# A change to a kernel

A Trainium2 kernel in Tile for eight cores. Each change is traced through the code before it is run; then its result is given, and at the end why.

## The inputs

From the reference program:

~~~python
D_MODEL = 1024
BATCH = 1
SEQ = 512
DEPTH = 2
N_ATTN_HEADS = 8
HEAD_DIM = 64
ATTN_WIDTH = N_ATTN_HEADS * HEAD_DIM
LRU_WIDTH = D_MODEL // 2
LRU_BLOCKS = 8
LRU_BLOCK = LRU_WIDTH // LRU_BLOCKS
LRU_CONV = 4
LRU_C = 8.0
CONV_WIDTH = D_MODEL // 2
CONV_KERNEL = 31
MOBA_BLOCK = 256
MOBA_TOPK = 3
MOBA_QCHUNK = 64
IDX_HEADS = 8
IDX_DIM = 64
DSA_TOPK_MAX = 256
DSA_QCHUNK = 128
REL_BUCKETS = 32
REL_MAX_EXACT = REL_BUCKETS // 2
REL_MAX_DIST = 128
D_FF = 2816
EPS = 1e-6
NEG = -1e30
EVEN_SPLITS = (LRU_WIDTH, LRU_WIDTH, ATTN_WIDTH, ATTN_WIDTH, ATTN_WIDTH)
ODD_SPLITS = (2 * CONV_WIDTH, ATTN_WIDTH, ATTN_WIDTH, ATTN_WIDTH, IDX_HEADS * IDX_DIM, IDX_DIM, IDX_HEADS)
kernel_name = 'hybrid_rglru_moba_conformer_dsa_macaron'
~~~

## The kernel

This version passes the check below. Parts that the changes do not touch are left out, as marked.

~~~python
import math
import numpy as np
import concourse.bass as bass
from concourse import mybir
dt = mybir.dt
Act = mybir.ActivationFunctionType
Alu = mybir.AluOpType
AX = mybir.AxisListType
GROUPS = [list(range(8))]
EIGHT = ("core_a", "core_b", "hbm")
EPS = 1e-6
NEG = -1e30
SEQ = 512
NCH = 2
N = SEQ // NCH
NB = N // 128
NT = N // 8
HG = 128 // NT
NG = 8 // HG
FB = [(0, 128), (128, 128), (256, 96)]
RS = 256.0
# ... lines 22 to 37 left out
def kernel(tc, ins, outs):
    nc = tc.nc
    V, S, G, PE, SY = nc.vector, nc.scalar, nc.gpsimd, nc.tensor, nc.sync
    out = outs[0]
    f32, f16, bf = dt.float32, dt.float16, dt.bfloat16
    pid = nc.partition_id()
# ... lines 44 to 49 left out
    oh_t = nc.inline_tensor(oh.astype(ml_dtypes.bfloat16), "tbl_onehot")
# ... lines 51 to 58 left out
    tp_t = nc.inline_tensor(tp.reshape(8 * NCH * 2 * NT, 1), "tbl_pos")
# ... lines 60 to 70 left out
    mt_t = nc.inline_tensor(mt, "tbl_misc")
    es_t = nc.inline_tensor(es.reshape(8, NG * 128), "tbl_hsel")
    from contextlib import ExitStack
    with ExitStack() as ctx:
        wp = ctx.enter_context(tc.sbuf_pool(name="wp", bufs=1))
        sp = ctx.enter_context(tc.sbuf_pool(name="sp", bufs=1))
# ... lines 77 to 80 left out
        pd = ctx.enter_context(tc.psum_pool(name="pd", bufs=2))
        ps_ = ctx.enter_context(tc.psum_pool(name="ps", bufs=2))
        def t32(shape, d=f32):
            return p32.tile(shape, d, name="t32")
        def tb(shape, d=f32):
            return ts.tile(shape, d, name="tb", bufs=3)
        def t16(shape, d=f16):
            return p16.tile(shape, d, name="t16")
# ... lines 89 to 91 left out
            return pd.tile([128, 512], f32, name="dn")
        def smps():
            return ps_.tile([128, 512], f32, name="sm")
        xo = [sp.tile([NT, 1024], bf, name="xo%d" % c) for c in range(NCH)]
        eyef = wp.tile([128, 128], f32, name="eyef")
        gst = wp.tile([48, 128], bf, name="gst")
        xr8 = ins["x"][0].rearrange("(a r p) f -> a (r p) f", r=8, p=16)
        for c in range(NCH):
            SY.dma_start(out=xo[c][:], in_=xr8[c * NB:(c + 1) * NB, bass.ds(pid * 16, 16), :])
        S.dma_start(out=eyef[:], in_=eye_t[:, :])
# ... lines 102 to 191 stand in the diff
        gT16 = wp.tile([128, 48], f32, name="gT16")
        vT = wp.tile([128, 64], f32, name="vT")
        T = wp.tile([128, 512], bf, name="T")
        dwd = wp.tile([128, 16, 64], f16, name="dwd")
        cmask = [wp.tile([2 * NT, 256], bf, name="cmask%d" % c) for c in range(NCH)]
        cl = wp.tile([64, 4], f32, name="cl")
        nb = wp.tile([64, 2], f32, name="nb")
        ncl = wp.tile([64, 2], f32, name="ncl")
        qg = {nm: wp.tile([128, 1], f32, name="qg" + nm) for nm in ("evqk", "odqk")}
        xT = [wp.tile([128, 8, NT], f32, name="xT%d" % c) for c in range(NCH)]
        def lnexp_set():
            S.preload_act_table_set("natural_log_exp_and_others")
        def tanh_set():
            S.preload_act_table_set("exp_and_others")
        def gcol(which, layer, t=None):
            o = which * 16 + layer * 8
            return (t or gT16)[:, o:o + 8]
        def vcol(nm, lo=0, hi=64, off=0):
            return vT[lo:hi, row[nm] + off:row[nm] + off + 1]
        def newton(o, i, P, F, lo=0, scale=1.0, eps=EPS):
            x = ts.tile([128, F], f32, name="nwx")[lo:lo + P, :]
            t = ts.tile([128, F], f32, name="nwt")[lo:lo + P, :]
            V.tensor_scalar(out=x, in0=i, scalar1=scale, scalar2=eps, op0=Alu.mult, op1=Alu.add)
            ti = t.bitcast(dt.int32)
            V.tensor_scalar(out=ti, in0=x.bitcast(dt.int32), scalar1=1, scalar2=None, op0=Alu.arith_shift_right)
            V.tensor_scalar(out=o.bitcast(dt.int32), in0=ti, scalar1=-1.0, scalar2=float(0x5f3759df), op0=Alu.mult, op1=Alu.add)
            for _ in range(2):
# ... lines 219 to 224 stand in the diff
                for o, i, kind, pat in sends:
                    inc += cc.remote_dma_broadcast_einops(o, i, remote_sem=cc.sems[0], **{kind: pat})
                cc.wait_inc(cc.sems[0], inc, acquire=[dst])
        class St:
            pass
        st = [St() for _ in range(NCH)]
# ... lines 231 to 233 left out
        def rview(t, lo=0, hi=128):
            return t[lo:hi].rearrange("q r (a p) -> q a r p", p=16)
        def tok(ap):
            return ap.rearrange("q (a r p) -> q a r p", a=NB, p=16)
        progs = [[] for _ in range(NCH)]
        def seg(c, name, fn, pe=0.0, dve=0.0, lat=0.3, need=()):
# ... lines 240 to 245 stand in the diff
            V.tensor_copy(eyeh[:], eyef[:])
            p = smps()
            PE.matmul(p[:, 0:48], gst[:], eyeb[0:48, 0:48], start=True, stop=True)
            V.tensor_copy(gT[:], p[:, 0:48])
            V.tensor_scalar(out=gT16[:], in0=p[:, 0:48], scalar1=1.0 / 16, scalar2=None, op0=Alu.mult)
        def setup1():
            p = smps()
            PE.matmul(p[:, 0:64], vst[:], eyeb[0:64, 0:64], start=True, stop=True)
            V.tensor_copy(vT[:], p[:, 0:64])
            for nm in qg:
                V.tensor_copy(qg[nm][:], vT[:, row[nm]:row[nm] + 1])
                V.tensor_scalar(out=qg[nm][0:64, :], in0=qg[nm][0:64, :], scalar1=0.125, scalar2=None, op0=Alu.mult)
            lam = vcol("lam")
# ... lines 259 to 265 left out
            V.tensor_scalar(out=nb[:], in0=vT[0:64, row["rab"]:row["rab"] + 2], scalar1=0.5, scalar2=None, op0=Alu.mult)
# ... lines 267 to 285 left out
                G.tensor_scalar(out=dwd[:, j, :], in0=dbl, scalar1=vT[:, row["dw"] + j:row["dw"] + j + 1], scalar2=None, op0=Alu.mult)
        def x0(c):
# ... lines 288 to 291 left out
        def send_h(c, g, hl):
            s = st[c]
            x = xT[c]
            s.own = sp.tile([128, 2, 8, NT], f16, name="own%d" % c)
            s.hT = sp.tile([128, 8, 2, 8, NT], f16, name="hT%d" % c)
            gb = g.unsqueeze(2).to_broadcast([128, 8, NT])
            if hl:
                xg = t32([128, 8, NT])
                V.tensor_tensor(out=xg[:], in0=x[:], in1=gb, op=Alu.mult)
                S.activation(s.own[:, 0], xg[:], Act.Copy)
                V.tensor_tensor(out=s.own[:, 1], in0=xg[:], in1=s.own[:, 0], op=Alu.subtract)
                coll("h%d" % c, s.hT[:], [(s.hT[:].rearrange("p r l k t -> p r (l k t)"), s.own[:].rearrange("p l k t -> p (l k t)"), "repeat", "R p f -> S p R f")])
            else:
                V.tensor_tensor(out=s.own[:, 0], in0=x[:], in1=gb, op=Alu.mult)
# ... lines 306 to 319 stand in the diff
            s = st[c]
            wg, wu, wd = W[key]
            o, m = FB[mb]
            npass = 2 if first else 1
            if mb == 0:
                s.ah = sp.tile([128, 3, N], f16, name="ah%d" % c)
                if first:
                    s.al = sp.tile([128, 3, N], f16, name="al%d" % c)
            p = mmps()
            for j, wt in enumerate((wg, wu)):
                for kb in range(8):
                    for ip in range(npass):
                        PE.matmul(p[0:m, j * N:(j + 1) * N], wt[:, kb, o:o + m], hview(s.hT, ip, kb), start=(kb == 0 and ip == 0), stop=(kb == 7 and ip == npass - 1))
            pg, pu = p[0:m, 0:N], p[0:m, N:2 * N]
# ... lines 334 to 347 stand in the diff
            nl = 2 if first else 1
            part = sp.tile([128, 8, 2, 4, NT], f16, name="part%s%d" % ("" if hf == 0 else "b", c))
            rcv = sp.tile([128, 8, 2, 4, NT], f16, name="rcv%s%d" % ("A" if hf == 0 else "B", c))
            if hf == 0:
                s.rcv = []
            s.rcv.append(rcv)
            for pr in range(2):
                p = dnps()
                for f2 in range(2):
                    fb = hf * 4 + pr * 2 + f2
# ... lines 358 to 363 left out
                dst = part[:, :, 0, pr * 2:pr * 2 + 2, :].rearrange("q r f (a p) -> q (f a) r p", p=16)
# ... lines 365 to 373 left out
        def ffn_red(c, hf, first):
            s = st[c]
            nl = 2 if first else 1
            F = 4 * NT
            p = smps()
            for r in range(8):
                for l in range(nl):
                    PE.matmul(p[:, 0:F], eyeh[:], s.rcv[hf][:, r, l].rearrange("p k t -> p (k t)"), start=(r == 0 and l == 0), stop=(r == 7 and l == nl - 1))
            xf = xT[c][:, hf * 4:hf * 4 + 4, :]
            pv = p[:, 0:F].rearrange("q (k t) -> q k t", k=4)
            t = t32([128, 4, NT])
            V.scalar_tensor_tensor(out=t[:], in0=pv, scalar=0.5, in1=s.r[:].unsqueeze(1).to_broadcast([128, 4, NT]), op0=Alu.mult, op1=Alu.mult)
            V.tensor_tensor(out=xf, in0=t[:], in1=xf, op=Alu.add)
        def add_ffn(c, key, first, nxt):
# ... lines 388 to 394 stand in the diff
                seg(c, P + "r%d" % hf, lambda c=c, hf=hf: ffn_red(c, hf, first), pe=0.5 * k, dve=0.4, lat=0.2, need=(P + "d%d" % hf,))
            if nxt:
# ... lines 397 to 403 stand in the diff
            for kb in range(8):
                for ip in range(2):
                    PE.matmul(p[:, 0:N], w[:, kb, 0:128], hview(s.hT, ip, kb), start=(kb == 0 and ip == 0), stop=(kb == 7 and ip == 1))
            s.qkr = t32([128, N])
# ... lines 408 to 420 stand in the diff
                V.tensor_copy(rx[:].rearrange("p (h d) -> p h d", h=2), s.rq[:, 2 * b:2 * b + 2].unsqueeze(2).to_broadcast([128, 2, 64]))
                s.rx.append(rx)
        def qk_fin(c, gname, KA, KL):
            s = st[c]
            p = smps()
            for b in range(NB):
# ... lines 427 to 442 stand in the diff
            for kb in range(8):
                PE.matmul(p[0:64, 0:N], w[:, kb, o:o + 64], hview(s.hT, 0, kb), start=(kb == 0), stop=(kb == 7))
            s.vt = t16([64, N])
            V.tensor_tensor(out=tok(s.vt[:]), in0=tok(p[0:64, 0:N]), in1=rview(s.rT, 0, 64), op=Alu.mult)
        def v_tr(c, VV):
            s = st[c]
            p = smps()
            for a in range(NB):
                PE.matmul(p[:, a * 64:(a + 1) * 64], s.vt[:, a * 128:(a + 1) * 128], eyeh[0:64, 0:64], start=True, stop=True)
            S.activation(VV[:, c * NB:(c + 1) * NB, :].rearrange("p a d -> p (a d)"), p[:, 0:NB * 64], Act.Copy)
        def att_l(c, a, KA, KL, masked):
# ... lines 454 to 465 left out
            P = t16([128, 512])
# ... lines 467 to 471 left out
        def att_t(c, a):
# ... lines 473 to 475 left out
            P, D = s.att[a]
# ... lines 477 to 479 left out
            PT = t16([128, 512])
            h = max(128, kw // 2 // 128 * 128)
            V.tensor_copy(PT[:, 0:h], pt[:, 0:h])
            if kw > h:
                S.activation(PT[:, h:kw], pt[:, h:kw], Act.Copy)
            s.att[a] = PT
        def att_o(c, a, VV):
            s = st[c]
            i = c * NB + a
            po = smps()
# ... lines 490 to 499 stand in the diff
            w = W[key]
            for fb in range(8):
                for r in range(8):
                    PE.matmul(p[:, fb * NT:(fb + 1) * NT], w[:, r, fb * 128:(fb + 1) * 128], s.yr[:, r, :], start=(r == 0), stop=(r == 7))
            xf = xT[c][:].rearrange("p k t -> p (k t)")
            V.tensor_tensor(out=xf, in0=p[:, 0:8 * NT], in1=xf, op=Alu.add)
        m0 = St()
        def m0_init():
            m0.KA = sp.tile([128, 512], f16, name="KA")
            m0.KL = sp.tile([128, 512], f16, name="KL")
            V.memset(m0.KL[64:128, :], 0.0)
            m0.VV = sp.tile([128, 4, 64], f16, name="VV")
            m0.xrp = sp.tile([64, 3 + 512], f32, name="isc0")
            V.memset(m0.xrp[:, 0:3], 0.0)
            m0.H = sp.tile([128, 512], f32, name="isc1")
        def m0_xg(c):
# ... lines 516 to 521 stand in the diff
                PE.matmul(p[:, 0:N], w[:, kb, 192:320], hview(s.hT, 0, kb), start=(kb == 0), stop=(kb == 7))
            V.tensor_tensor(out=tok(m0.xrp[:, 3 + c * N:3 + (c + 1) * N]), in0=tok(p[0:64, 0:N]), in1=rview(s.rT, 0, 64), op=Alu.mult)
            s.ga = t32([128, N])
            V.tensor_tensor(out=tok(s.ga[64:128, :]), in0=tok(p[64:128, 0:N]), in1=rview(s.rT, 64, 128), op=Alu.mult)
        def m0_conv(c):
            s = st[c]
            xc = t32([64, N])
            xrp = m0.xrp
            V.tensor_scalar(out=xc[:], in0=xrp[:, c * N:c * N + N], scalar1=vcol("cw"), scalar2=vcol("cb"), op0=Alu.mult, op1=Alu.add)
            for k in range(1, 4):
                V.scalar_tensor_tensor(out=xc[:], in0=xrp[:, c * N + k:c * N + k + N], scalar=vcol("cw", off=k), in1=xc[:], op0=Alu.mult, op1=Alu.add)
            s.xc = xc
            s.xh = t16([64, N])
            S.activation(s.xh[:], xc[:], Act.Copy)
        def m0_lg(c):
            s = st[c]
            p = mmps()
# ... lines 539 to 565 stand in the diff
            H = m0.H
            V.scalar_tensor_tensor(out=s.li[:], in0=s.li[:], scalar=0.5, in1=s.th[:], op0=Alu.mult, op1=Alu.mult)
            V.tensor_tensor_scan(out=H[0:64, cs], data0=s.la[:], data1=s.li[:], initial=(0.0 if c == 0 else H[0:64, c * N - 1:c * N]), op0=Alu.mult, op1=Alu.add)
            S.activation(H[64:128, cs], H[0:64, cs], Act.Copy, scale=0.5)
            V.tensor_tensor(out=s.y[64:128].rearrange("q r (a p) -> q a r p", p=16), in0=tok(H[64:128, cs]), in1=tok(s.ga[64:128, :]), op=Alu.mult)
        def add_m0(c):
            P = "m0."
# ... lines 573 to 592 stand in the diff
            m1.KA = sp.tile([128, 512], f16, name="KA")
            m1.KL = sp.tile([128, 512], f16, name="KL")
            V.memset(m1.KL[64:128, :], 0.0)
            m1.VV = sp.tile([128, 4, 64], f16, name="VV")
            m1.KI = sp.tile([128, 512], f16, name="KI")
            m1.KIL = sp.tile([128, 512], f16, name="KIL")
            V.memset(m1.KIL[64:128, :], 0.0)
            m1.cp = sp.tile([128, 30 + 512], f16, name="cp")
            V.memset(m1.cp[:, 0:30], 0.0)
        def m1_qi(c):
            s = st[c]
# ... lines 604 to 640 left out
        def m1_ki(c):
            s = st[c]
            wq = W["odqi"]
            cs = slice(c * N, (c + 1) * N)
# ... lines 645 to 664 left out
        def m1_isc(c):
            s = st[c]
            kh = (c + 1) * N // 2
            pi = dnps()
# ... lines 669 to 671 left out
            s.isc = sp.tile([2 * NT, 256], f32, name="isc%d" % c)
# ... lines 673 to 684 left out
        def m1_mask(c):
# ... lines 686 to 693 left out
            mk = t16([2 * NT, 256], bf)
            V.tensor_scalar(out=mk[:, 0:kh], in0=s.isc[:, 0:kh], scalar1=thr[:], scalar2=NEG, op0=Alu.is_lt, op1=Alu.mult)
            s.MK = sp.tile([128, NB, 512], bf, name="MK%d" % c)
            coll("y%d" % c, s.MK[:], [(s.MK[:, a, h * kh:(h + 1) * kh], mk[h * NT + a * 16:h * NT + (a + 1) * 16, 0:kh], "repeat", "R p k -> S (R p) k") for a in range(NB) for h in range(2)])
        def m1_cg(c):
            s = st[c]
            w = W["od"]
            p = mmps()
            for kb in range(8):
                PE.matmul(p[:, 0:N], w[:, kb, 128:256], hview(s.hT, 0, kb), start=(kb == 0), stop=(kb == 7))
# ... lines 704 to 711 stand in the diff
        def m1_dw(c):
            s = st[c]
            cp = m1.cp
# ... lines 715 to 720 left out
            for a in range(NB):
                S.activation(s.y[64:128, :, a * 16:(a + 1) * 16], p[0:64, a * 128:(a + 1) * 128].rearrange("q (r p) -> q r p", p=16), Act.Identity, bias=vcol("dwb"))
        def m1_ln1(c):
            s = st[c]
            p = smps()
            for r in range(8):
                PE.matmul(p[64:128, 0:NT], onesb[64:128, 0:64], s.yc[64:128, r, :], start=(r == 0), stop=(r == 7))
            s.mu = ts.tile([128, 2, NT], f32, name="mu")
            V.tensor_scalar(out=s.mu[64:128, 0, :], in0=p[64:128, 0:NT], scalar1=2.0 * RS, scalar2=None, op0=Alu.mult)
            s.cen = t32([128, 8, NT])
            V.tensor_tensor(out=s.cen[64:128], in0=s.yc[64:128], in1=s.mu[64:128, 0, :].unsqueeze(1).to_broadcast([64, 8, NT]), op=Alu.subtract)
            s.c2 = t16([128, 8, NT], bf)
            S.activation(s.c2[64:128], s.cen[64:128], Act.Square)
        def m1_ln2(c):
            s = st[c]
# ... lines 736 to 759 stand in the diff
            seg(c, P + "qi", lambda: m1_qi(c), pe=2.2, dve=0.9, lat=0.3, need=("m1.h0",))
            seg(c, P + "wi", lambda: m1_wi(c), pe=0.5, dve=0.4, lat=0.2)
            seg(c, P + "wi2", lambda: m1_wi2(c), pe=0.2, dve=0.4, lat=0.2, need=(P + "wi",))
            seg(c, P + "ki", lambda: m1_ki(c), pe=1.9, dve=1.0, lat=0.6, need=("m1.h",))
            for g in range(NG):
                seg(c, P + "s%d" % g, lambda g=g: m1_score(c, g), pe=0.25 * (c + 1), lat=0.7, need=(P + "ki", P + "qi"))
            seg(c, P + "isc", lambda: m1_isc(c), pe=1.0 * (c + 1), dve=0.4 * (c + 1), lat=0.2, need=(P + "s%d" % (NG - 1), P + "wi2"))
# ... lines 767 to 780 stand in the diff
                if it % 2 == 1 and other:
                    n_, f_, a_, b_, l_, d_ = other.pop(0)
                    seg(c, n_, f_, a_, b_, l_, d_)
            seg(c, P + "mask", lambda: m1_mask(c), dve=1.4, lat=1.6, need=(P + "top15",))
            for n_, f_, a_, b_, l_, d_ in other:
                seg(c, n_, f_, a_, b_, l_, d_)
            for a in range(NB):
                seg(c, P + "l%d" % a, lambda a=a: att_l(c, a, m1.KA, m1.KL, True), pe=0.15 * 4 * (c * NB + a + 1) / 2, dve=0.8, lat=0.8, need=(P + "fin", P + "mask"))
            for a in range(NB):
                seg(c, P + "t%d" % a, lambda a=a: att_t(c, a), pe=0.3, dve=0.4, lat=0.4, need=(P + "l%d" % a, P + "vt"))
            for a in range(NB):
# ... lines 792 to 815 left out
        for c in range(NCH):
            add_ffn(c, "f10", True, ("m0", (1, 0), True, "f10.r1"))
            if c == 0:
                seg(0, "s2", lambda: (setup2(), m0_init()), pe=0.5, dve=1.5)
            add_m0(c)
            add_ffn(c, "f20", False, ("f11", (0, 1), False, "f20.r1"))
            add_ffn(c, "f11", False, ("m1", (1, 1), True, "f11.r1"))
            if c == 0:
                seg(0, "m1i", m1_init, dve=0.5)
            add_m1(c)
            add_ffn(c, "f21", False, None)
            seg(c, "out", lambda c=c: outp(c), pe=1.8, dve=0.6, need=("f21.r1",))
        order = []
# ... lines 829 to 835 stand in the diff
            for c in range(NCH):
                if ptr[c] >= len(progs[c]):
                    continue
                name, fn, pe, dve, lat, need = progs[c][ptr[c]]
                if (c, name) in FORCE and FORCE[(c, name)] not in done:
                    continue
                if c > 0 and name.startswith(("m0.", "m1.")) and not name.endswith((".h", ".h0")) and (0, name) not in done:
                    continue
                t = max([ready[c][n] for n in need] or [0.0])
                if pe > 0:
# ... lines 846 to 852 stand in the diff
            if pe > 0:
                pe_free = t + pe
# ... lines 855 to 858 left out
            ready[c][name] = e + lat
            done.add((c, name))
            ptr[c] += 1
            order.append((c, name, fn, t))
        E = mybir.EngineType
# ... lines 864 to 866 stand in the diff
~~~

## The check

Each version is built for the chip and then run in the instruction-level simulator with its race detector on. The run must end, and the outputs must be finite and agree with the reference within bounds. A version can fail by a data race, a semaphore race, a deadlock, NaN or inf, wrong values, a read of memory that it has not written, or a refusal by the build. The simulator fills memory that was never written with NaN and refuses most reads of bytes that still belong to an earlier tile. Tile gives a tile its slot at its first write; tiles of one tag take their slots in the order in which the code first writes them, while other ready work may be reordered; a deadlock over slots is found when the kernel is built.

## Change 1, to the kernel above

~~~diff
--- before.py
+++ after.py
@@ -102,90 +102,98 @@
         for j, nm in enumerate(("ffn1_norm", "mix_norm", "ffn2_norm")):
             S.dma_start(out=gst[j * 16:(j + 1) * 16, :], in_=ins[nm][:, :].rearrange("l (k p) -> (l k) p", p=128))
         W = {}
-        def load_ffn(key, pre, layer, tag):
+        def dma(dst, src):
+            V.memset(dst[0:1] if len(dst.shape) == 2 else dst[0:1, 0:1], 0.0)
+            SY.dma_start(out=dst, in_=src)
+        def load_up(key, pre, layer, tag, gate=True):
             wg = wp.tile([128, 8, 352], bf, name="wg" + tag)
             wu = wp.tile([128, 8, 352], bf, name="wu" + tag)
+            W[key] = [wg, wu, None]
+            for t, nm in ((wg, "_w_gate"), (wu, "_w_up")):
+                (dma if gate else SY.dma_start)(t[:], ins[pre + nm][layer].rearrange("(k p) f -> p k f", p=128))
+        def load_down(key, pre, layer, tag):
             wd = wp.tile([128, 3, 1024], bf, name="wd" + tag)
-            SY.dma_start(out=wg[:], in_=ins[pre + "_w_gate"][layer].rearrange("(k p) f -> p k f", p=128))
-            SY.dma_start(out=wu[:], in_=ins[pre + "_w_up"][layer].rearrange("(k p) f -> p k f", p=128))
             d = ins[pre + "_w_down"][layer]
-            SY.dma_start(out=wd[:, 0:2, :], in_=d[0:256, :].rearrange("(k p) f -> p k f", p=128))
-            SY.dma_start(out=wd[0:96, 2, :], in_=d[256:352, :])
-            W[key] = (wg, wu, wd)
+            dma(wd[:, 0:2, :], d[0:256, :].rearrange("(k p) f -> p k f", p=128))
+            dma(wd[0:96, 2, :], d[256:352, :])
+            W[key][2] = wd
         def load_cols(key, src, segs, dyn):
-            t = wp.tile([128, 8, sum(n for _, n in segs)], bf, name="wc" + key)
-            o = 0
-            for s0, n in segs:
+            if key not in W:
+                W[key] = wp.tile([128, 8, sum(n for _, _, n in segs)], bf, name="wc" + key)
+            t = W[key]
+            for o, s0, n in segs:
                 sl = src[:, bass.ds(pid * 64 + s0, n)] if dyn else src[:, s0:s0 + n]
-                SY.dma_start(out=t[:, :, o:o + n], in_=sl.rearrange("(k p) f -> p k f", p=128))
-                o += n
-            W[key] = t
-        def load_wout(key, src):
-            t = wp.tile([128, 8, 1024], bf, name="wo")
-            SY.dma_start(out=t[0:64, :, :], in_=src[512:1024, :].rearrange("(r p) f -> p r f", p=64))
-            SY.dma_start(out=t[64:128, :, :], in_=src[0:512, :].rearrange("(r p) f -> p r f", p=64))
-            W[key] = t
-        load_ffn("f10", "ffn1", 0, "A")
+                dma(t[:, :, o:o + n], sl.rearrange("(k p) f -> p k f", p=128))
+        def load_wout(key, src, hf):
+            if key not in W:
+                W[key] = wp.tile([128, 8, 1024], bf, name="wo")
+            t = W[key]
+            if hf == 0:
+                dma(t[0:64, :, :], src[512:1024, :].rearrange("(r p) f -> p r f", p=64))
+            else:
+                dma(t[64:128, :, :], src[0:512, :].rearrange("(r p) f -> p r f", p=64))
+        load_up("f10", "ffn1", 0, "A", gate=False)
         vst = wp.tile([64, 128], bf, name="vst")
         V.memset(vst[:], 0.0)
-        row = {}
-        nrow = 0
-        def vrow(nm, eng, lo=None, hi=None):
-            nonlocal nrow
-            if lo is not None:
-                eng.dma_start(out=vst[nrow:nrow + 1, 0:64], in_=lo)
-            if hi is not None:
-                eng.dma_start(out=vst[nrow:nrow + 1, 64:128], in_=hi)
+        row, nrow = {}, 0
+        for nm, n in (("evqk", 1), ("rab", 1), ("ixb", 1), ("lam", 1), ("cb", 1), ("cw", 4), ("odqk", 1), ("dwb", 1), ("dw", 16), ("lng", 8), ("lnb", 8)):
             row[nm] = nrow
-            nrow += 1
-        vrow("evqk", G, ins["ev_q_norm"][:, :], ins["ev_k_norm"][:, :])
-        vrow("rab", G, ins["ev_ra_b"][:, :])
-        vrow("ixb", G, ins["ev_ix_b"][:, :])
-        vrow("lam", G, ins["ev_lambda"][:, :])
-        vrow("cb", G, ins["ev_conv_b"][:, :])
-        row["cw"] = nrow
-        G.dma_start(out=vst[nrow:nrow + 4, 0:64], in_=ins["ev_conv_w"][0, :, :])
-        nrow += 4
-        vrow("odqk", S, ins["od_q_norm"][:, :], ins["od_k_norm"][:, :])
-        vrow("dwb", S, ins["od_dw_b"][:, :])
-        row["dw"] = nrow
-        S.dma_start(out=vst[nrow:nrow + 15, :], in_=ins["od_dw_w"][0, 0:30, :].rearrange("(j e) c -> j (e c)", e=2))
-        S.dma_start(out=vst[nrow + 15:nrow + 16, 0:64], in_=ins["od_dw_w"][0, 30:31, :])
-        nrow += 16
-        row["lng"] = nrow
-        S.dma_start(out=vst[nrow:nrow + 8, 64:128], in_=ins["od_ln_g"][0, :].rearrange("(r c) -> r c", c=64))
-        nrow += 8
-        row["lnb"] = nrow
-        S.dma_start(out=vst[nrow:nrow + 8, 64:128], in_=ins["od_ln_b"][0, :].rearrange("(r c) -> r c", c=64))
-        nrow += 8
+            nrow += n
         ohs = wp.tile([33, 640], bf, name="ohs")
-        G.dma_start(out=ohs[:], in_=oh_t[:, :])
         rbv = wp.tile([33, 1], bf, name="rbv")
         V.memset(rbv[32:33, :], NEG)
-        G.dma_start(out=rbv[0:32, :], in_=ins["rel_bias"][:, :])
         misc = wp.tile([128, 2 + NT + 64], f32, name="misc")
-        G.dma_start(out=misc[:], in_=mt_t[:, :])
         bones, irep, dbl = misc[:, 0:2], misc[:, 2:2 + NT], misc[:, 2 + NT:]
         hsel = wp.tile([8, NG, 128], f32, name="hsel")
-        G.dma_start(out=hsel[:].rearrange("p g h -> p (g h)"), in_=es_t[:, :])
-        pos = []
-        for c in range(NCH):
-            t = wp.tile([2 * NT, 1], f32, name="pos%d" % c)
-            G.dma_start(out=t[:], in_=tp_t[bass.ds(pid * (NCH * 2 * NT) + c * 2 * NT, 2 * NT), :])
-            pos.append(t)
-        load_cols("ev", ins["ev_w_in"][0], [(1024, 64), (1536, 64), (2048, 64), (512, 64), (0, 64)], True)
+        pos = [wp.tile([2 * NT, 1], f32, name="pos%d" % c) for c in range(NCH)]
         lw = wp.tile([64, 128], bf, name="lw")
-        SY.dma_start(out=lw[:, 0:64], in_=ins["ev_ra_w"][0, 0])
-        SY.dma_start(out=lw[:, 64:128], in_=ins["ev_ix_w"][0, 0])
-        load_wout("evo", ins["ev_w_out"][0])
-        load_ffn("f20", "ffn2", 0, "B")
-        load_cols("od", ins["od_w_in"][0], [(1024, 64), (1536, 64), (0, 64), (512, 64), (2048, 64)], True)
-        load_cols("odqi", ins["od_w_in"][0], [(2560, 512), (3072, 72)], False)
-        load_ffn("f11", "ffn1", 1, "A")
-        load_wout("odo", ins["od_w_out"][0])
-        load_ffn("f21", "ffn2", 1, "B")
+        def load_small():
+            def r1(nm, src, lo):
+                n, w = src.shape
+                SY.dma_start(out=vst[row[nm]:row[nm] + n, lo:lo + w], in_=src)
+            dma(vst[row["evqk"]:row["evqk"] + 1, 0:64], ins["ev_q_norm"][:, :])
+            r1("evqk", ins["ev_k_norm"][:, :], 64)
+            r1("rab", ins["ev_ra_b"][:, :], 0)
+            r1("ixb", ins["ev_ix_b"][:, :], 0)
+            r1("lam", ins["ev_lambda"][:, :], 0)
+            r1("cb", ins["ev_conv_b"][:, :], 0)
+            r1("cw", ins["ev_conv_w"][0, :, :], 0)
+            r1("odqk", ins["od_q_norm"][:, :], 0)
+            r1("odqk", ins["od_k_norm"][:, :], 64)
+            r1("dwb", ins["od_dw_b"][:, :], 0)
+            SY.dma_start(out=vst[row["dw"]:row["dw"] + 15, :], in_=ins["od_dw_w"][0, 0:30, :].rearrange("(j e) c -> j (e c)", e=2))
+            SY.dma_start(out=vst[row["dw"] + 15:row["dw"] + 16, 0:64], in_=ins["od_dw_w"][0, 30:31, :])
+            r1("lng", ins["od_ln_g"][0, :].rearrange("(r c) -> r c", c=64), 64)
+            r1("lnb", ins["od_ln_b"][0, :].rearrange("(r c) -> r c", c=64), 64)
+        def load_tabs():
+            SY.dma_start(out=ohs[:], in_=oh_t[:, :])
+            SY.dma_start(out=rbv[0:32, :], in_=ins["rel_bias"][:, :])
+            SY.dma_start(out=misc[:], in_=mt_t[:, :])
+            SY.dma_start(out=hsel[:].rearrange("p g h -> p (g h)"), in_=es_t[:, :])
+            for c in range(NCH):
+                SY.dma_start(out=pos[c][:], in_=tp_t[bass.ds(pid * (NCH * 2 * NT) + c * 2 * NT, 2 * NT), :])
+            SY.dma_start(out=lw[:, 0:64], in_=ins["ev_ra_w"][0, 0])
+            SY.dma_start(out=lw[:, 64:128], in_=ins["ev_ix_w"][0, 0])
+        evw, odw = ins["ev_w_in"][0], ins["od_w_in"][0]
+        GATE = {
+            (1, "f10.h"): [lambda: load_down("f10", "ffn1", 0, "A"), load_small],
+            (0, "f10.u2"): [load_tabs, lambda: load_cols("ev", evw, [(0, 1024, 64), (64, 1536, 64), (192, 512, 64), (256, 0, 64), (128, 2048, 64)], True)],
+            (1, "f10.u0"): [lambda: load_wout("evo", ins["ev_w_out"][0], 0)],
+            (1, "f10.u2"): [lambda: load_wout("evo", ins["ev_w_out"][0], 1)],
+            (0, "m0.xg"): [lambda: load_up("f20", "ffn2", 0, "B")],
+            (0, "m0.fin"): [lambda: load_down("f20", "ffn2", 0, "B")],
+            (0, "m0.t0"): [lambda: load_cols("od", odw, [(0, 1024, 64), (64, 1536, 64), (128, 0, 64), (192, 512, 64), (256, 2048, 64)], True)],
+            (1, "m0.xg"): [lambda: load_cols("odqi", odw, [(0, 2560, 512), (512, 3072, 72)], False)],
+            (1, "m0.fin"): [lambda: load_up("f11", "ffn1", 1, "A")],
+            (1, "m0.t0"): [lambda: load_down("f11", "ffn1", 1, "A")],
+            (0, "f20.u2"): [lambda: load_wout("odo", ins["od_w_out"][0], 0)],
+            (1, "f20.u2"): [lambda: load_wout("odo", ins["od_w_out"][0], 1)],
+            (0, "m1.isc"): [lambda: load_up("f21", "ffn2", 1, "B"), lambda: load_down("f21", "ffn2", 1, "B")],
+        }
         onesb = wp.tile([128, 128], bf, name="onesb")
         onesf = wp.tile([128, 128], f32, name="onesf")
+        epsA = wp.tile([128, 1], f32, name="epsA")
+        epsB = wp.tile([128, 1], f32, name="epsB")
         eyeb = wp.tile([128, 128], bf, name="eyeb")
         eyeh = wp.tile([128, 128], f16, name="eyeh")
         gT = wp.tile([128, 48], f32, name="gT")
@@ -219,6 +227,13 @@
                 V.tensor_tensor(out=t, in0=o, in1=o, op=Alu.mult)
                 V.scalar_tensor_tensor(out=t, in0=t, scalar=-0.5, in1=x, op0=Alu.mult, op1=Alu.mult)
                 V.scalar_tensor_tensor(out=o, in0=t, scalar=1.5, in1=o, op0=Alu.add, op1=Alu.mult)
+        def rsq(o, i, scale=1.0, eps=0):
+            S.activation(o, i, Act.Ln, scale=scale, bias=eps)
+            S.activation(o, o, Act.Exp, scale=-0.5)
+        def sigmoid(o, clamped):
+            S.activation(o, clamped, Act.Exp, scale=-1.0)
+            S.activation(o, o, Act.Ln, bias=1.0)
+            S.activation(o, o, Act.Exp, scale=-1.0)
         def coll(stream, dst, sends):
             with tc.collective(replica_groups=GROUPS, shared_outs=[dst], sems=1, stream=stream) as cc:
                 inc = 0
@@ -240,6 +255,8 @@
             progs[c].append((name, fn, pe, dve, lat, tuple(need)))
         def setup0():
             V.memset(onesf[:], 1.0 / 1024.0 / RS)
+            V.memset(epsA[:], EPS)
+            V.memset(epsB[:], EPS / RS)
             V.memset(onesb[:], 1.0 / 1024.0 / RS)
             tanh_set()
             V.tensor_copy(eyeb[:], eyef[:])
@@ -306,14 +323,17 @@
                 coll("h%d" % c, s.hT[:], [(s.hT[:, :, 0].rearrange("p r k t -> p r (k t)"), s.own[:, 0].rearrange("p k t -> p (k t)"), "repeat", "R p f -> S p R f")])
             s.nsq = t32([128, 8, NT]) if hl else t16([128, 8, NT], bf)
             S.activation(s.nsq[:], x[:], Act.Square)
-        def send_r(c, hl):
+        def send_r(c, hl, fast):
             s = st[c]
             p = smps()
             ones = onesf if hl else onesb
             for fb in range(8):
                 PE.matmul(p[:, 0:NT], ones[:], s.nsq[:, fb, :], start=(fb == 0), stop=(fb == 7))
             s.r = sp.tile([128, NT], f32, name="rown%d" % c)
-            newton(s.r[:], p[:, 0:NT], 128, NT, eps=EPS / RS)
+            if fast:
+                rsq(s.r[:], p[:, 0:NT], eps=epsB[:])
+            else:
+                newton(s.r[:], p[:, 0:NT], 128, NT, eps=EPS / RS)
             s.rT = sp.tile([128, 8, NT], f32, name="rT%d" % c)
             coll("r%d" % c, s.rT[:], [(s.rT[:], s.r[:], "repeat", "R p t -> S p R t")])
         def ffn_up(c, key, mb, first):
@@ -334,14 +354,17 @@
             gg = t32([128, N])
             sg = t32([128, N])
             V.tensor_tensor(out=tok(gg[0:m, :]), in0=tok(pg), in1=rview(s.rT, 0, m), op=Alu.mult)
-            S.activation(sg[0:m, :], gg[0:m, :], Act.Tanh, scale=0.5)
-            V.scalar_tensor_tensor(out=sg[0:m, :], in0=sg[0:m, :], scalar=1.0, in1=gg[0:m, :], op0=Alu.add, op1=Alu.mult)
             if first:
+                S.activation(sg[0:m, :], gg[0:m, :], Act.Tanh, scale=0.5)
+                V.scalar_tensor_tensor(out=sg[0:m, :], in0=sg[0:m, :], scalar=1.0, in1=gg[0:m, :], op0=Alu.add, op1=Alu.mult)
                 V.scalar_tensor_tensor(out=sg[0:m, :], in0=sg[0:m, :], scalar=0.5, in1=pu, op0=Alu.mult, op1=Alu.mult)
                 S.activation(s.ah[0:m, mb, :], sg[0:m, :], Act.Copy)
                 V.tensor_tensor(out=s.al[0:m, mb, :], in0=sg[0:m, :], in1=s.ah[0:m, mb, :], op=Alu.subtract)
             else:
-                V.scalar_tensor_tensor(out=s.ah[0:m, mb, :], in0=sg[0:m, :], scalar=0.5, in1=pu, op0=Alu.mult, op1=Alu.mult)
+                V.tensor_scalar(out=sg[0:m, :], in0=gg[0:m, :], scalar1=-80.0, scalar2=None, op0=Alu.max)
+                sigmoid(sg[0:m, :], sg[0:m, :])
+                V.tensor_tensor(out=gg[0:m, :], in0=gg[0:m, :], in1=pu, op=Alu.mult)
+                V.tensor_tensor(out=s.ah[0:m, mb, :], in0=sg[0:m, :], in1=gg[0:m, :], op=Alu.mult)
         def ffn_down(c, key, hf, first):
             s = st[c]
             wg, wu, wd = W[key]
@@ -388,7 +411,7 @@
             k = 2 if first else 1
             P = key + "."
             for mb in range(3):
-                seg(c, P + "u%d" % mb, lambda c=c, mb=mb: ffn_up(c, key, mb, first), pe=1.8 * k, dve=1.1 * k, lat=0.6, need=(P + "h",) if mb == 0 else ())
+                seg(c, P + "u%d" % mb, lambda c=c, mb=mb: ffn_up(c, key, mb, first), pe=1.8 * k, dve=1.1 * k, lat=0.6 if first else 1.6, need=(P + "h",) if mb == 0 else ())
             for hf in range(2):
                 seg(c, P + "d%d" % hf, lambda c=c, hf=hf: ffn_down(c, key, hf, first), pe=1.4 * k, dve=0.6 * (k - 1), lat=3.0, need=(P + "u2",))
             for hf in range(2):
@@ -397,7 +420,7 @@
                 add_norm(c, *nxt)
         def add_norm(c, nkey, g, hl, prev):
             seg(c, nkey + ".h0", lambda c=c: send_h(c, gcol(*g), hl), dve=0.9 if hl else 0.4, lat=0.4, need=(prev,))
-            seg(c, nkey + ".h", lambda c=c: send_r(c, hl), pe=1.0 if hl else 0.4, dve=2.1, lat=1.0, need=(nkey + ".h0",))
+            seg(c, nkey + ".h", lambda c=c: send_r(c, hl, nkey not in ("f10", "m0")), pe=1.0 if hl else 0.4, dve=2.1 if nkey in ("f10", "m0") else 0.0, lat=1.2, need=(nkey + ".h0",))
         def qk_proj(c, w):
             s = st[c]
             p = mmps()
@@ -408,13 +431,16 @@
             V.tensor_tensor(out=tok(s.qkr[:]), in0=tok(p[:, 0:N]), in1=rview(s.rT), op=Alu.mult)
             s.q2 = t32([128, N])
             S.activation(s.q2[:], s.qkr[:], Act.Square)
-        def qk_stat(c):
+        def qk_stat(c, fast):
             s = st[c]
             p = smps()
             for b in range(NB):
                 PE.matmul(p[:, 2 * b:2 * b + 2], s.q2[:, b * 128:(b + 1) * 128], bones, start=True, stop=True)
             s.rq = ts.tile([128, 2 * NB], f32, name="rq")
-            newton(s.rq[:], p[:, 0:2 * NB], 128, 2 * NB)
+            if fast:
+                rsq(s.rq[:], p[:, 0:2 * NB], eps=epsA[:])
+            else:
+                newton(s.rq[:], p[:, 0:2 * NB], 128, 2 * NB)
             s.rx = []
             for b in range(NB):
                 rx = ts.tile([128, 128], f32, name="rx")
@@ -427,16 +453,13 @@
                 PE.matmul(p[:, b * 128:(b + 1) * 128], s.rx[b][:], eyef[:], start=True, stop=True)
             qn = t32([128, N])
             V.scalar_tensor_tensor(out=qn[:], in0=s.qkr[:], scalar=qg[gname][:], in1=p[:, 0:N], op0=Alu.mult, op1=Alu.mult)
-            hi, lo = t16([128, N]), t16([128, N])
-            S.activation(hi[:], qn[:], Act.Copy)
-            V.tensor_tensor(out=lo[:], in0=qn[:], in1=hi[:], op=Alu.subtract)
             s.QA = t16([128, N])
             cs = slice(c * N, (c + 1) * N)
-            V.tensor_copy(s.QA[0:64, :], hi[0:64, :])
-            V.tensor_copy(KA[0:64, cs], hi[64:128, :])
-            V.tensor_copy(KA[64:128, cs], hi[64:128, :])
-            V.tensor_copy(s.QA[64:128, :], lo[0:64, :])
-            V.tensor_copy(KL[0:64, cs], lo[64:128, :])
+            S.activation(KA[64:128, cs], qn[64:128, :], Act.Copy)
+            S.activation(s.QA[0:64, :], qn[0:64, :], Act.Copy)
+            V.tensor_copy(KA[0:64, cs], qn[64:128, :])
+            V.tensor_tensor(out=KL[0:64, cs], in0=qn[64:128, :], in1=KA[64:128, cs], op=Alu.subtract)
+            V.tensor_tensor(out=s.QA[64:128, :], in0=qn[0:64, :], in1=s.QA[0:64, :], op=Alu.subtract)
         def v_proj(c, w, o):
             s = st[c]
             p = mmps()
@@ -490,10 +513,10 @@
             for kb in range(i + 1):
                 PE.matmul(po[0:64, 0:128], VV[:, kb, :], s.att[a][:, kb * 128:(kb + 1) * 128], start=(kb == 0), stop=(kb == i))
             S.activation(s.y[0:64, :, a * 16:(a + 1) * 16], po[0:64, 0:128].rearrange("q (r p) -> q r p", p=16), Act.Copy)
-        def send_y(c):
-            s = st[c]
-            s.yr = sp.tile([128, 8, NT], f16, name="yr%d" % c)
-            coll("y%d" % c, s.yr[:], [(s.yr[:], s.y[:], "rearrange", "R p S t -> S p R t")])
+        def send_part(c, lo, hi, stream, late=False):
+            s = st[c]
+            dst = s.yc if late else s.yr
+            coll(stream, dst[lo:hi], [(dst[lo:hi], s.y[lo:hi], "rearrange", "R p S t -> S p R t")])
         def mix_out(c, key):
             s = st[c]
             p = smps()
@@ -516,6 +539,7 @@
             s = st[c]
             w = W["ev"]
             s.y = sp.tile([128, 8, NT], f16, name="y%d" % c)
+            s.yr = sp.tile([128, 8, NT], f16, name="yr%d" % c)
             s.att = {}
             p = mmps()
             for kb in range(8):
@@ -539,27 +563,28 @@
             PE.matmul(p[0:64, 0:N], lw[:, 0:64], s.xh[:], start=True, stop=True)
             PE.matmul(p[0:64, N:2 * N], lw[:, 64:128], s.xh[:], start=True, stop=True)
             s.la, s.li, s.th = t32([64, N]), t32([64, N]), t32([64, N])
+            s.gx = t32([128, N])
+            S.activation(s.gx[64:128, :], s.ga[64:128, :], Act.Square)
+            tanh_set()
             S.activation(s.la[:], p[0:64, 0:N], Act.Tanh, scale=0.5, bias=nb[:, 0:1])
+            S.activation(s.th[:], s.la[:], Act.Tanh, scale=ncl[:, 1:2], bias=ncl[:, 1:2])
             S.activation(s.li[:], p[0:64, N:2 * N], Act.Tanh, scale=0.5, bias=nb[:, 1:2])
-            S.activation(s.th[:], s.la[:], Act.Tanh, scale=ncl[:, 1:2], bias=ncl[:, 1:2])
+            C1 = math.sqrt(2.0 / math.pi)
+            V.tensor_scalar(out=s.gx[64:128, :], in0=s.gx[64:128, :], scalar1=0.044715 * C1, scalar2=C1, op0=Alu.mult, op1=Alu.add)
+            V.tensor_tensor(out=s.gx[64:128, :], in0=s.ga[64:128, :], in1=s.gx[64:128, :], op=Alu.mult)
+            S.activation(s.gx[64:128, :], s.gx[64:128, :], Act.Tanh)
             S.activation(s.la[:], s.la[:], Act.Exp, scale=ncl[:, 0:1], bias=ncl[:, 0:1])
-            gx = t32([128, N])
-            S.activation(gx[64:128, :], s.ga[64:128, :], Act.Square)
             V.scalar_tensor_tensor(out=s.li[:], in0=s.li[:], scalar=1.0, in1=s.xc[:], op0=Alu.add, op1=Alu.mult)
+        def m0_ln(c):
+            s = st[c]
             t2 = t32([64, N])
-            V.tensor_scalar(out=t2[:], in0=s.th[:], scalar1=1.0, scalar2=None, op0=Alu.add)
-            V.reciprocal(t2[:], t2[:])
-            V.scalar_tensor_tensor(out=s.th[:], in0=s.th[:], scalar=2.0, in1=t2[:], op0=Alu.mult, op1=Alu.mult)
-            V.tensor_scalar(out=s.th[:], in0=s.th[:], scalar1=1e-18, scalar2=None, op0=Alu.max)
-            C1 = math.sqrt(2.0 / math.pi)
-            V.tensor_scalar(out=gx[64:128, :], in0=gx[64:128, :], scalar1=0.044715 * C1, scalar2=C1, op0=Alu.mult, op1=Alu.add)
-            V.tensor_tensor(out=gx[64:128, :], in0=s.ga[64:128, :], in1=gx[64:128, :], op=Alu.mult)
-            S.activation(gx[64:128, :], gx[64:128, :], Act.Tanh)
+            V.tensor_scalar(out=t2[:], in0=s.th[:], scalar1=2.0, scalar2=1e-18, op0=Alu.mult, op1=Alu.max)
             lnexp_set()
-            S.activation(s.th[:], s.th[:], Act.Ln)
+            S.activation(s.th[:], s.th[:], Act.Ln, bias=1.0)
+            S.activation(t2[:], t2[:], Act.Ln)
+            V.tensor_tensor(out=s.th[:], in0=t2[:], in1=s.th[:], op=Alu.subtract)
             S.activation(s.th[:], s.th[:], Act.Exp, scale=0.5)
-            tanh_set()
-            V.scalar_tensor_tensor(out=s.ga[64:128, :], in0=gx[64:128, :], scalar=1.0, in1=s.ga[64:128, :], op0=Alu.add, op1=Alu.mult)
+            V.scalar_tensor_tensor(out=s.ga[64:128, :], in0=s.gx[64:128, :], scalar=1.0, in1=s.ga[64:128, :], op0=Alu.add, op1=Alu.mult)
         def m0_scan(c):
             s = st[c]
             cs = slice(c * N, (c + 1) * N)
@@ -573,20 +598,22 @@
             KA, KL, VV = lambda: m0.KA, lambda: m0.KL, lambda: m0.VV
             seg(c, P + "qk", lambda: qk_proj(c, W["ev"]), pe=2.0, dve=0.4, lat=0.5, need=("m0.h",))
             seg(c, P + "xg", lambda: m0_xg(c), pe=1.0, dve=0.8, lat=0.2)
-            seg(c, P + "st", lambda: qk_stat(c), pe=0.2, dve=2.2, lat=0.2, need=(P + "qk",))
+            seg(c, P + "st", lambda: qk_stat(c, False), pe=0.2, dve=2.2, lat=0.2, need=(P + "qk",))
+            seg(c, P + "cv", lambda: m0_conv(c), dve=1.8, lat=0.4, need=(P + "xg",))
             seg(c, P + "v", lambda: v_proj(c, W["ev"], 128), pe=1.0, dve=0.4, lat=0.2)
-            seg(c, P + "cv", lambda: m0_conv(c), dve=1.5, lat=0.4, need=(P + "xg",))
+            seg(c, P + "lg", lambda: m0_lg(c), pe=0.3, dve=1.0, lat=1.5, need=(P + "cv",))
             seg(c, P + "fin", lambda: qk_fin(c, "evqk", m0.KA, m0.KL), pe=0.5, dve=1.4, lat=0.3, need=(P + "st",))
             seg(c, P + "vt", lambda: v_tr(c, m0.VV), pe=0.1, lat=0.4, need=(P + "v",))
             for a in range(NB):
                 seg(c, P + "l%d" % a, lambda a=a: att_l(c, a, m0.KA, m0.KL, False), pe=0.15 * 3 * (c * NB + a + 1) / 2, dve=0.8, lat=0.8, need=(P + "fin",))
-            seg(c, P + "lg", lambda: m0_lg(c), pe=0.3, dve=3.0, lat=3.0, need=(P + "cv",))
+            seg(c, P + "ln", lambda: m0_ln(c), dve=0.8, lat=1.6, need=(P + "lg",))
             for a in range(NB):
                 seg(c, P + "t%d" % a, lambda a=a: att_t(c, a), pe=0.3, dve=0.4, lat=0.4, need=(P + "l%d" % a, P + "vt"))
+            seg(c, P + "sc", lambda: m0_scan(c), dve=1.6, lat=2.0, need=(P + "ln",))
             for a in range(NB):
                 seg(c, P + "o%d" % a, lambda a=a: att_o(c, a, m0.VV), pe=0.2, lat=0.4, need=(P + "t%d" % a,))
-            seg(c, P + "sc", lambda: (m0_scan(c), send_y(c)), dve=1.6, lat=2.0, need=(P + "lg",))
-            seg(c, P + "out", lambda: mix_out(c, "evo"), pe=2.2, dve=0.4, lat=0.2, need=(P + "sc", P + "o%d" % (NB - 1)))
+            seg(c, P + "sy", lambda: send_part(c, 0, 128, "y%d" % c), lat=2.0, need=(P + "sc", P + "o%d" % (NB - 1),))
+            seg(c, P + "out", lambda: mix_out(c, "evo"), pe=2.2, dve=0.4, lat=0.2, need=(P + "sy",))
             add_norm(c, "f20", (2, 0), False, P + "out")
         m1 = St()
         def m1_init():
@@ -704,8 +731,8 @@
             cg = t32([128, N])
             V.tensor_tensor(out=tok(cg[:]), in0=tok(p[:, 0:N]), in1=rview(s.rT), op=Alu.mult)
             sgm = t32([64, N])
-            S.activation(sgm[:], cg[64:128, :], Act.Tanh, scale=0.5)
-            V.tensor_scalar(out=sgm[:], in0=sgm[:], scalar1=0.5, scalar2=0.5, op0=Alu.mult, op1=Alu.add)
+            V.tensor_scalar(out=sgm[:], in0=cg[64:128, :], scalar1=-80.0, scalar2=None, op0=Alu.max)
+            sigmoid(sgm[:], sgm[:])
             cp = m1.cp
             V.tensor_tensor(out=cp[0:64, 30 + c * N:30 + (c + 1) * N], in0=cg[0:64, :], in1=sgm[:], op=Alu.mult)
             S.activation(cp[64:128, 29 + c * N:29 + (c + 1) * N], cp[0:64, 30 + c * N:30 + (c + 1) * N], Act.Copy)
@@ -736,24 +763,20 @@
             p = smps()
             for r in range(8):
                 PE.matmul(p[64:128, 0:NT], onesb[64:128, 0:64], s.c2[64:128, r, :], start=(r == 0), stop=(r == 7))
-            newton(s.mu[64:128, 1, :], p[64:128, 0:NT], 64, NT, lo=64, scale=2.0 * RS)
+            rsq(s.mu[64:128, 1, :], p[64:128, 0:NT], scale=2.0 * RS, eps=epsA[64:128, :])
             cen = s.cen
             V.tensor_tensor(out=cen[64:128], in0=cen[64:128], in1=s.mu[64:128, 1, :].unsqueeze(1).to_broadcast([64, 8, NT]), op=Alu.mult)
             for nm, op in (("lng", Alu.mult), ("lnb", Alu.add)):
                 V.tensor_tensor(out=cen[64:128], in0=cen[64:128], in1=vT[64:128, row[nm]:row[nm] + 8].unsqueeze(2).to_broadcast([64, 8, NT]), op=op)
             sg = t32([128, 8, NT])
-            S.activation(sg[64:128], cen[64:128], Act.Tanh, scale=0.5)
-            V.scalar_tensor_tensor(out=sg[64:128], in0=sg[64:128], scalar=1.0, in1=cen[64:128], op0=Alu.add, op1=Alu.mult)
-            V.tensor_scalar(out=s.yr[64:128], in0=sg[64:128], scalar1=0.5, scalar2=None, op0=Alu.mult)
-        def send_part(c, lo, hi, stream):
-            s = st[c]
-            dst = s.yc if lo else s.yr
-            coll(stream, dst[lo:hi], [(dst[lo:hi], s.y[lo:hi], "rearrange", "R p S t -> S p R t")])
+            V.tensor_scalar(out=sg[64:128], in0=cen[64:128], scalar1=-80.0, scalar2=None, op0=Alu.max)
+            sigmoid(sg[64:128], sg[64:128])
+            V.tensor_tensor(out=s.yr[64:128], in0=sg[64:128], in1=cen[64:128], op=Alu.mult)
         def m1_yc(c):
             s = st[c]
             s.yr = sp.tile([128, 8, NT], f16, name="yr%d" % c)
             s.yc = sp.tile([128, 8, NT], f16, name="yc%d" % c)
-            send_part(c, 64, 128, "r%d" % c)
+            send_part(c, 64, 128, "r%d" % c, True)
         def add_m1(c):
             P = "m1."
             w = lambda: W["od"]
@@ -767,14 +790,14 @@
             other = [
                 (P + "qk", lambda: qk_proj(c, w()), 2.0, 0.4, 0.5, ()),
                 (P + "cg", lambda: m1_cg(c), 1.0, 1.0, 0.6, ()),
-                (P + "st", lambda: qk_stat(c), 0.2, 2.2, 0.2, (P + "qk",)),
+                (P + "st", lambda: qk_stat(c, True), 0.2, 0.3, 1.0, (P + "qk",)),
                 (P + "v", lambda: v_proj(c, w(), 256), 1.0, 0.4, 0.2, ()),
                 (P + "dw", lambda: m1_dw(c), 2.0, 0.0, 0.6, (P + "cg",)),
                 (P + "fin", lambda: qk_fin(c, "odqk", m1.KA, m1.KL), 0.5, 1.4, 0.3, (P + "st",)),
                 (P + "yc", lambda: m1_yc(c), 0.0, 0.0, 1.8, (P + "dw",)),
                 (P + "vt", lambda: v_tr(c, m1.VV), 0.1, 0.0, 0.4, (P + "v",)),
                 (P + "ln1", lambda: m1_ln1(c), 0.3, 0.5, 0.4, (P + "yc",)),
-                (P + "ln2", lambda: m1_ln2(c), 0.3, 4.0, 0.4, (P + "ln1",)),
+                (P + "ln2", lambda: m1_ln2(c), 0.3, 1.8, 1.6, (P + "ln1",)),
             ]
             for it in range(16):
                 seg(c, P + "top%d" % it, lambda it=it: m1_top(c, it), dve=0.35 * (c + 1) + 0.2, lat=0.1, need=(P + "isc",) if it == 0 else (P + "top%d" % (it - 1),))
@@ -829,7 +852,7 @@
         ptr = [0] * NCH
         ready = [dict() for _ in range(NCH)]
         pe_free = dve_free = 0.0
-        FORCE = {(0, "f10.d0"): (1, "s1"), (1, "x0"): (0, "s0")}
+        FORCE = {(0, "s2"): (1, "s1"), (0, "f10.u0"): (1, "f10.h"), (1, "x0"): (0, "s0")}
         done = set()
         while any(ptr[c] < len(progs[c]) for c in range(NCH)):
             best = None
@@ -846,7 +869,7 @@
                     t = max(t, pe_free)
                 if dve > 0 and pe == 0:
                     t = max(t, dve_free)
-                if best is None or t < best[0] - 1e-6:
+                if best is None or t < best[0] - 0.5:
                     best = (t, c)
             t, c = best
             name, fn, pe, dve, lat, need = progs[c][ptr[c]]
@@ -864,3 +887,6 @@
         with tc.manual_schedule(engines={E.PE, E.Activation, E.DVE}):
             for c, name, fn, t in order:
                 fn()
+                for ld in GATE.pop((c, name), ()):
+                    ld()
+            assert not GATE
~~~

### Trace

1. The hunks, in order.
- Loads: `dma` puts a DVE memset before an SY DMA. `load_up` (but for f10's, called directly with gate=False), `load_down`, `load_cols`, `load_wout`, `load_small` and `load_tabs` run from `GATE` after named segments. Tags wgA/B, wuA/B, wdA/B, wcev, wcod, wcodqi, wo; vst and the small tables; new epsA, epsB.
- `rsq` and `sigmoid` (Ln/Exp) are added, and setup0 writes the eps tiles.
- `send_r`, `qk_stat` and `m1_ln2` use `rsq`; `ffn_up` (not first), `m1_cg` and `m1_ln2` use `sigmoid`.
- `qk_fin` writes KA, KL and QA straight from qn.
- `send_part` replaces `send_y`; yr moves to `m0_xg`; `m0_lg` splits into `m0_lg` and `m0_ln`, with s.gx.
- Segment costs and order, FORCE, the tie margin 0.5, and the GATE loop.

2. Operands of `dma`. `t[:, :, o:o + n]` is 3-D, so the memset covers `dst[0:1, 0:1]`, one partition and n columns. `wd[0:96, 2, :]` is 2-D, so it covers one row. The start partitions are 0 or 64, and `vst[row["evqk"]...]` is row 0. All of these bytes are overwritten by the DMA, which follows the memset by the write-after-write dependency.

3. vst rows. Sizes 1,1,1,1,1,4,1,1,16,8,8 give 43 of 64 rows, and `vcol` uses the same names. rab, ixb and cw land at columns 0:64, lng/lnb at 64:128, as before. setup1 reads vst; `load_small` runs after (1, "f10.h"). The place of s1 in `progs[1]` stands in lines left out, so this is not decided here.

4. New arithmetic. With x clamped at -80, exp(80) is about 5.5e34, finite in fp32; Ln of one plus that is 80, and exp(-80) is finite. For large x, exp(-x) goes to 0 and the result to 1. `rsq` gives exp(-0.5 ln(scale*i + eps)), which is the inverse root. `epsB` = EPS/RS matches `newton(..., eps=EPS / RS)`. Both eps tiles are written in setup0 before any fast use, since only f20 and later norms are fast. These close.

5. `m0_ln`: the old value was sqrt(max(2th/(1+th), 1e-18)). The new one is exp(0.5(ln max(2th,1e-18) - ln(1+th))), the same up to the floor. s.li and s.la are not touched between the two segments. Lifetime of s.gx in the t32 ring: the bufs of p32 are left out.

6. `qk_fin`: KL takes `qn[64:128]` and `KA[64:128]`, both SBUF inputs starting in quadrant 2; QA's low half takes two inputs in quadrant 0. The Trainium skill's VectorE page warns about two SBUF inputs in different quadrants; neither pair does that. KA[64:128] is written by the activation before KL reads it.

7. Is W[key] filled before use? `ffn_up` unpacks `wg, wu, wd = W[key]`, with wd unused there. `ffn_down` of chunk 0 on f10 follows (0, "f10.u0"), forced after (1, "f10.h"), where `load_down` ran. ev is loaded at (0, "f10.u2"), f20 at (0, "m0.xg") and (0, "m0.fin"), both ahead in `progs[0]`.

8. Slot reuse, wp having `bufs=1`. f11 reuses wgA at (1, "m0.fin"): chunk 1's f10.u2 and d1 are earlier in `progs[1]`, and (0, "m0.fin") must be done first, so chunk 0's are too. No later reader of f10 remains.

9. odo reuses tag `wo` from evo: `W[key] = wp.tile([128, 8, 1024], bf, name="wo")`. Its first write is the DVE memset after (0, "f20.u2"). evo's last reader is (1, "m0.out"), through `mix_out(c, "evo")`. Nothing in FORCE or in the "m0."/"m1." rule puts (1, "m0.out") before (0, "f20.u2"). Which comes first in `order`?

10. The greedy run, taking DVE cost as queued after PE (the lines computing e are left out). From chunk 0's f10.u0 at 0: its three u's end at 10.8; chunk 1's u0 goes to 14.4; chunk 0's d0, d1 to 20; chunk 1's u1 to 23.6, chunk 0's r0, r1 to 25.6; chunk 1's u2 to 29.2. So both halves of evo are loaded well before use. Chunk 0's m0.h goes at about 34.8, m0.qk at 39.1, lg near 48, ln near 53, sc near 55, sy at 59, out near 62.

11. Chunk 1: d0, d1, r0, r1 fill PE until about 44, m0.h0 near 54.5, m0.h near 55.8 and, with 2.1 of DVE and 1.2 of latency, qk near 60.3. From there cv is near 69 and lg can start only near 71.

12. Chunk 0 after out: f20.h0 near 68.5, f20.h 69.3, ready 70.9. u0 has t = 70.9 against lg of chunk 1 at 71.1; chunk 0 wins, since chunk 1 must be lower by more than 0.5. u1 has t = 72.7 against 72.7, and u2 has 74.5 against 74.5; ties go to chunk 0. So (0, "f20.u2") is taken near 74.5, before chunk 1's lg.

13. Could chunk 1's out still be earlier under another e? After lg come latencies 1.5, 1.6, 2.0 and 2.0 plus DVE 1.0, 0.8 and 1.6 before out, over 10. Even with no DVE queueing after m0.h at 55.8, lg is near 64.6 and out near 75 or later, while chunk 0's u2 would also move earlier. The chunks lag by roughly the f10 work of one chunk, more than chunk 0's span from out to f20.u2. The order holds with some margin, though it is an estimate.

14. Consequence. `manual_schedule` includes E.DVE, so the order written is the order kept. The DVE meets the memset of odo after (0, "f20.u2") and needs the wo slot, still held by evo. evo is freed only after the PE matmuls of (1, "m0.out"). Those read `s.yr`, which needs `send_part` of s.y, whose rows 64:128 come from `m0_scan(1)` on the DVE, queued behind that memset. This is a cycle. Previously the odo load was only an SY DMA, which could wait without holding the DVE.

15. Remaining places. f21 reuses B at (0, "m1.isc"): chunk 0 has passed all of f11 by then, and (1, "f20.d1") is probably earlier. `send_part(c, 64, 128, ..., True)` picks s.yc as before, and the m0 call sends all 128 partitions into s.yr, written nowhere else in m0.

16. The most likely first failure is the slot cycle on `wo`, met when the kernel is built. It depends on an order estimated with a few unseen cost lines; if chunk 1's out came first, no other printed line would fail. The forecast is a deadlock.

Verdict before the run: it deadlocks (chance of passing: 30 in 100).

### Result

The version deadlocked.

~~~text
concourse.bass_interp.DeadlockException: Deadlock detected!
Tile wo_1368 (needed by I-1369, InstMemset from kernel.py::106) is waiting for a slot of tag 'wo' (without tag= or offset=, a tile's tag is its name) of pool 'wp' (bufs=1); all of that tag's slots are held by wo_509.
Tile dn_1433 (needed by I-1434, InstMatmult from kernel.py::384) is waiting for a slot of tag 'dn' (without tag= or offset=, a tile's tag is its name) of pool 'pd' (bufs=2); all of that tag's slots are held by dn_1411, dn_1419.
If the tiles on a line above must be live at the same time, raise bufs= for their tag or give some of them another tag.
Core 0, ins I-1370, InstDMACopy from kernel.py::107 deadlocked waiting for instruction I-1369, InstMemset from kernel.py::106 to complete in instruction I-1370
Core 0, ins I-1383, InstTensorScalarPtr from kernel.py::573 deadlocked waiting for instruction I-1369, InstMemset from kernel.py::106 to start in instruction I-1383
Core 0, ins I-1384, InstTensorTensor from kernel.py::574 deadlocked waiting for instruction I-1383, InstTensorScalarPtr from kernel.py::573 to complete in instruction I-1384
Core 0, ins I-1385, InstActivation from kernel.py::575 deadlocked waiting for instruction I-1384, InstTensorTensor from kernel.py::574 to complete in instruction I-1385
Core 0, ins I-1386, InstActivation from kernel.py::576 deadlocked waiting for instruction I-1385, InstActivation from kernel.py::575 to start in instruction I-1386
Core 0, ins I-1387, InstTensorScalarPtr from kernel.py::577 deadlocked waiting for instruction I-1384, InstTensorTensor from kernel.py::574 to start in instruction I-1387
Core 0, ins I-1392, InstTensorScalarPtr from kernel.py::455 deadlocked waiting for instruction I-1387, InstTensorScalarPtr from kernel.py::577 to start in instruction I-1392
Core 0, ins I-1394, InstActivation from kernel.py::458 deadlocked waiting for instruction I-1392, InstTensorScalarPtr from kernel.py::455 to complete in instruction I-1394
[cut]
~~~

## Trying a fix

Steps 9 and 14 of the trace found this fault. wo_1368 is odo, and the memset I-1369 at kernel.py::106 needs the single slot of wp that wo_509, evo, holds. The DVE work at 573 and 455 queues behind it; the wait for dn_1433 likely follows. The odo gates must follow (1, "m0.out"), and the f21 gate, equally unordered, (1, "f20.d1").

~~~diff
--- before.py
+++ after.py
@@ -187,7 +187,7 @@
             (1, "m0.fin"): [lambda: load_up("f11", "ffn1", 1, "A")],
             (1, "m0.t0"): [lambda: load_down("f11", "ffn1", 1, "A")],
-            (0, "f20.u2"): [lambda: load_wout("odo", ins["od_w_out"][0], 0)],
+            (1, "m0.out"): [lambda: load_wout("odo", ins["od_w_out"][0], 0)],
             (1, "f20.u2"): [lambda: load_wout("odo", ins["od_w_out"][0], 1)],
-            (0, "m1.isc"): [lambda: load_up("f21", "ffn2", 1, "B"), lambda: load_down("f21", "ffn2", 1, "B")],
+            (1, "f20.d1"): [lambda: load_up("f21", "ffn2", 1, "B"), lambda: load_down("f21", "ffn2", 1, "B")],
         }
         onesb = wp.tile([128, 128], bf, name="onesb")
~~~

Every reader of evo is written before the first odo memset, since chunk 0's m0.out must precede chunk 1's. The B tiles are likewise past their last f20 reader, because chunk 0 reaches f20.d1 long before. No tile size changes. The new risk is a weight missing when chunk 0 first uses odo or f21, but sixteen top segments stand ahead of that. A numerical or ordering fault hidden by the deadlock weighs more. Chance of passing: 72 in 100.

The patched version stopped with an error in the simulator.

~~~text
concourse.bass_interp.WorkerFailure: Worker process crashed during simulation: 1 (exit code 1)
Worker 1 raised AssertionError: Valid range for Ln on the Scalar Engine is [-1.8446744073709552e19, 1.8446744073709552e19], got 3.1867647e19
~~~

### A second try, on top of the first

The deadlock over wo is gone: the run now reaches the simulation and shows a fault that it hid. The message gives Ln an upper bound of 1.8446744e19, which is 2 to the 64th, and a value of 3.1867647e19. In `sigmoid` the first Exp has scale -1.0, and Ln with bias 1.0 takes one plus its result. The natural log of 3.19e19 is about 44.9, so a clamped input was near -44.9. Step 4 tested the clamp of -80.0 only against fp32, where exp(80), 5.5e34, is finite; Ln's bound needs -x of at most about 44.36. The message names no line; `ffn_up`, `m1_cg` and `m1_ln2` all clamp at -80.0, so all three need a tighter floor. At -40.0 the argument is at most 2.35e17. Changing the floor keeps the Ln/Exp form that the change introduced.

~~~diff
--- before.py
+++ after.py
@@ -362,5 +362,5 @@
                 V.tensor_tensor(out=s.al[0:m, mb, :], in0=sg[0:m, :], in1=s.ah[0:m, mb, :], op=Alu.subtract)
             else:
-                V.tensor_scalar(out=sg[0:m, :], in0=gg[0:m, :], scalar1=-80.0, scalar2=None, op0=Alu.max)
+                V.tensor_scalar(out=sg[0:m, :], in0=gg[0:m, :], scalar1=-40.0, scalar2=None, op0=Alu.max)
                 sigmoid(sg[0:m, :], sg[0:m, :])
                 V.tensor_tensor(out=gg[0:m, :], in0=gg[0:m, :], in1=pu, op=Alu.mult)
@@ -732,5 +732,5 @@
             V.tensor_tensor(out=tok(cg[:]), in0=tok(p[:, 0:N]), in1=rview(s.rT), op=Alu.mult)
             sgm = t32([64, N])
-            V.tensor_scalar(out=sgm[:], in0=cg[64:128, :], scalar1=-80.0, scalar2=None, op0=Alu.max)
+            V.tensor_scalar(out=sgm[:], in0=cg[64:128, :], scalar1=-40.0, scalar2=None, op0=Alu.max)
             sigmoid(sgm[:], sgm[:])
             cp = m1.cp
@@ -770,5 +770,5 @@
                 V.tensor_tensor(out=cen[64:128], in0=cen[64:128], in1=vT[64:128, row[nm]:row[nm] + 8].unsqueeze(2).to_broadcast([64, 8, NT]), op=op)
             sg = t32([128, 8, NT])
-            V.tensor_scalar(out=sg[64:128], in0=cen[64:128], scalar1=-80.0, scalar2=None, op0=Alu.max)
+            V.tensor_scalar(out=sg[64:128], in0=cen[64:128], scalar1=-40.0, scalar2=None, op0=Alu.max)
             sigmoid(sg[64:128], sg[64:128])
             V.tensor_tensor(out=s.yr[64:128], in0=sg[64:128], in1=cen[64:128], op=Alu.mult)
~~~

Every `sigmoid` argument to Ln now stays near 2.35e17 or below, about eighty times under the bound. The floor turns a sigmoid below 4.2e-18 into that value, so even a gate of -1000 gives a product of only 4e-15 before the other factor, far under float16 resolution. The Ln of `rsq` sees mean squares plus an eps, and that of `m0_ln` sees at most about 2. A later race or a wrong value remains possible. Chance of passing: 80 in 100.

The patched version passed the check.

The run confirms that the kernel now builds, simulates and matches; it was not run on a chip. The patch cures both faults, and gives up the earlier load of odo's first half; the second half keeps its gate. Whether the f21 load now comes earlier or later rests on the left-out cost lines. The f21 move was not tested alone. "because chunk 0 reaches f20.d1 long before" is an estimate: no printed rule puts (0, "f20.d1") before (1, "f20.d1"). The runs do not show which clamp passed Ln's bound.

## Why change 1 failed

A tile's first write takes its slot, by the check's text, and an engine named in `manual_schedule` keeps code order, so a blocked memset holds all DVE work behind it. Before the change `load_wout` used `SY.dma_start` only, outside the named engines. Second rule: the simulator refuses Ln inputs beyond 2 to the 64th, so a clamp must fit the next function's range too. Those gates used Tanh before, without Ln.

On a chip. The build stops while the instructions are being ordered, so no program exists and nothing reaches a chip.

The trace in hindsight. Steps 9 and 14 decided the first stop, and they hold. Recounted: 43 vst rows; lg to out, 7.1 of latency plus 3.4 of DVE, 10.5; f20 u's at 70.9, 72.7, 74.5. Steps 10 to 13 rest on e lines left out; chunk 1's `m0_lg` queued behind the memset bears out their order. Step 15's "probably earlier" for f21 was a guess that no run settles: the patched version orders chunk 1's f20 readers before that load. Step 4 closed the -80.0 clamp on fp32 range alone, and step 16 expected no other printed line to fail; the second stop shows that Ln's narrower range decides, and the patched version uses -40.0. Step 3's place of s1 and step 5's t32 ring rested on left-out lines; the passing run gives no sign of a fault in either.

To carry over. When weight loads into a `bufs=1` tag gain a first write on a manually ordered compute engine, check that no reader of the old tile, in any chunk, depends on work that this engine has queued behind that write; readers that all come before the write in the issue order are enough for this. When a function is rebuilt from others, check each intermediate value against the input range of the function that takes it, not only against its dtype.
